# Retiming of the first block's gMLP output projection and the output-weight preparation around the attention loop, with two early probability-transpose evacuations moved between engines

A Trainium2 kernel in Tile, reviewed for correctness before it was run.

## The reference

~~~python
import jax, jax.numpy as jnp
from jax import lax
import numpy as np
D_MODEL = 1024
BATCH = 1
SEQ = 512
DEPTH = 1
D_MIX = D_MODEL
N_HEADS = 8
N_KV_HEADS = 2
HEAD_DIM = 64
D_ATTN = N_HEADS * HEAD_DIM
D_KV = N_KV_HEADS * HEAD_DIM
WINDOW = 128
BLOCK = 128
D_GMLP = D_MIX - D_ATTN
CHUNK = 128
N_GMLP_GROUPS = 8
GMLP_GROUP_DIM = D_GMLP // N_GMLP_GROUPS
D_IN = D_ATTN + 2 * D_KV + 2 * D_GMLP
N_EXPERTS = 16
CAPACITY_FACTOR = 2
D_FF_EXPERT = 2816
EPS = 1e-6
MASK_VALUE = -1e30
kernel_name = "hymba_ec_hybrid_encoder_block"
def rms_norm(x, g):
    xf = x.astype(jnp.float32)
    y = xf * lax.rsqrt(jnp.mean(xf * xf, axis=-1, keepdims=True) + EPS)
    return (y * g.astype(jnp.float32)).astype(x.dtype)
def layer_norm(x, g, b):
    xf = x.astype(jnp.float32)
    mu = jnp.mean(xf, axis=-1, keepdims=True)
    xc = xf - mu
    y = xc * lax.rsqrt(jnp.mean(xc * xc, axis=-1, keepdims=True) + EPS)
    return (y * g.astype(jnp.float32) + b.astype(jnp.float32)).astype(x.dtype)
def modulate(h, shift, scale):
    return h * (1 + scale[:, None, :]) + shift[:, None, :]
def alibi_slopes(n):
    return jnp.exp2(-8.0 * jnp.arange(1, n + 1, dtype=jnp.float32) / n)
def windowed_gqa(q, k, v, sink):
    b, s = q.shape[:2]
    nb = s // BLOCK
    g = N_HEADS // N_KV_HEADS
    qb = q.reshape(b, nb, BLOCK, N_KV_HEADS, g, HEAD_DIM)
    def band(t):
        tp = jnp.pad(t, ((0, 0), (BLOCK, BLOCK), (0, 0), (0, 0)))
        tp = tp.reshape(b, nb + 2, BLOCK, N_KV_HEADS, HEAD_DIM)
        return jnp.concatenate([tp[:, :-2], tp[:, 1:-1], tp[:, 2:]], axis=2)
    kb, vb = band(k), band(v)
    scores = jnp.einsum('bnqkgd,bnskd->bnkgqs', qb, kb).astype(jnp.float32) * (HEAD_DIM ** -0.5)
    blk = jnp.arange(nb)[:, None] * BLOCK
    q_pos = blk + jnp.arange(BLOCK)[None, :]
    k_pos = blk - BLOCK + jnp.arange(3 * BLOCK)[None, :]
    dist = jnp.abs(q_pos[:, :, None] - k_pos[:, None, :])
    valid = (dist <= WINDOW) & (k_pos[:, None, :] >= 0) & (k_pos[:, None, :] < s)
    slopes = alibi_slopes(N_HEADS).reshape(N_KV_HEADS, g)
    scores = scores - slopes[:, :, None, None] * dist[None, :, None, None].astype(jnp.float32)
    scores = jnp.where(valid[None, :, None, None], scores, MASK_VALUE)
    sink_l = sink.astype(jnp.float32).reshape(N_KV_HEADS, g)[:, :, None]
    m = jnp.maximum(scores.max(axis=-1), sink_l)
    p = jnp.exp(scores - m[..., None])
    denom = p.sum(axis=-1) + jnp.exp(sink_l - m)
    probs = (p / denom[..., None]).astype(v.dtype)
    out = jnp.einsum('bnkgqs,bnskd->bnqkgd', probs, vb)
    return out.reshape(b, s, D_ATTN)
def spatial_gating(u, v, ln_g, ln_b, w_s, b_s):
    b, s = v.shape[:2]
    nb = s // CHUNK
    vn = layer_norm(v, ln_g, ln_b).reshape(b, nb, CHUNK, N_GMLP_GROUPS, GMLP_GROUP_DIM)
    z = jnp.einsum('gts,bnsgc->bntgc', w_s, vn) + b_s.T[:, :, None]
    return u * z.reshape(b, s, D_GMLP)
def expert_choice_ffn(h, w_router, w_gate, w_up, w_down):
    b, s, d = h.shape
    cap = CAPACITY_FACTOR * s // N_EXPERTS
    aff = jax.nn.softmax((h @ w_router).astype(jnp.float32), axis=-1)
    gates, idx = lax.top_k(jnp.swapaxes(aff, 1, 2), cap)
    xs = jax.vmap(lambda hb, ib: hb[ib])(h, idx)
    hid = jax.nn.silu(jnp.einsum('becd,edf->becf', xs, w_gate)) * jnp.einsum('becd,edf->becf', xs, w_up)
    out = jnp.einsum('becf,efd->becd', hid, w_down) * gates[..., None].astype(h.dtype)
    return jax.vmap(lambda ob, ib: jnp.zeros((s, d), h.dtype).at[ib.reshape(-1)].add(ob.reshape(-1, d)))(out, idx)
def setup_inputs(seed: int = 0) -> dict:
    key = jax.random.key(seed)
    ks = jax.random.split(key, 24)
    nrm = jax.random.normal
    L, D = DEPTH, D_MODEL
    return {
        "x": nrm(ks[0], (BATCH, SEQ, D), jnp.float32),
        "c": nrm(ks[1], (BATCH, D), jnp.float32),
        "w_ada": nrm(ks[2], (L, D, 6 * D), jnp.float32) * (0.5 * D ** -0.5),
        "b_ada": 0.01 * nrm(ks[3], (L, 6 * D), jnp.float32),
        "norm_pre_mix": 1.0 + 0.1 * nrm(ks[4], (L, D), jnp.float32),
        "norm_post_mix": 1.0 + 0.1 * nrm(ks[5], (L, D), jnp.float32),
        "w_in": nrm(ks[6], (L, D, D_IN), jnp.float32) * D ** -0.5,
        "sink": 0.5 * nrm(ks[7], (L, N_HEADS), jnp.float32),
        "sgu_ln_g": 1.0 + 0.1 * nrm(ks[8], (L, D_GMLP), jnp.float32),
        "sgu_ln_b": 0.01 * nrm(ks[9], (L, D_GMLP), jnp.float32),
        "w_s": nrm(ks[10], (L, N_GMLP_GROUPS, CHUNK, CHUNK), jnp.float32) * CHUNK ** -0.5,
        "b_s": 1.0 + 0.1 * nrm(ks[11], (L, N_GMLP_GROUPS, CHUNK), jnp.float32),
        "norm_out_attn": 1.0 + 0.1 * nrm(ks[12], (L, D_ATTN), jnp.float32),
        "norm_out_gmlp": 1.0 + 0.1 * nrm(ks[13], (L, D_GMLP), jnp.float32),
        "w_out": nrm(ks[14], (L, D_MIX, D), jnp.float32) * D_MIX ** -0.5,
        "norm_pre_ffn": 1.0 + 0.1 * nrm(ks[15], (L, D), jnp.float32),
        "norm_post_ffn": 1.0 + 0.1 * nrm(ks[16], (L, D), jnp.float32),
        "w_router": nrm(ks[17], (L, D, N_EXPERTS), jnp.float32) * D ** -0.5,
        "w_gate": nrm(ks[18], (L, N_EXPERTS, D, D_FF_EXPERT), jnp.float32) * D ** -0.5,
        "w_up": nrm(ks[19], (L, N_EXPERTS, D, D_FF_EXPERT), jnp.float32) * D ** -0.5,
        "w_down": nrm(ks[20], (L, N_EXPERTS, D_FF_EXPERT, D), jnp.float32) * D_FF_EXPERT ** -0.5,
    }
def reference(x, c, w_ada, b_ada, norm_pre_mix, norm_post_mix, w_in, sink, sgu_ln_g, sgu_ln_b,
              w_s, b_s, norm_out_attn, norm_out_gmlp, w_out, norm_pre_ffn, norm_post_ffn,
              w_router, w_gate, w_up, w_down):
    b, s, _ = x.shape
    for l in range(DEPTH):
        mod = jax.nn.silu(c) @ w_ada[l] + b_ada[l]
        shift1, scale1, gate1, shift2, scale2, gate2 = jnp.split(mod, 6, axis=-1)
        h = modulate(rms_norm(x, norm_pre_mix[l]), shift1, scale1)
        proj = h @ w_in[l]
        q, k, v, zg = jnp.split(proj, [D_ATTN, D_ATTN + D_KV, D_ATTN + 2 * D_KV], axis=-1)
        attn = windowed_gqa(q.reshape(b, s, N_HEADS, HEAD_DIM),
                            k.reshape(b, s, N_KV_HEADS, HEAD_DIM),
                            v.reshape(b, s, N_KV_HEADS, HEAD_DIM), sink[l])
        u, vg = jnp.split(jax.nn.gelu(zg), 2, axis=-1)
        gm = spatial_gating(u, vg, sgu_ln_g[l], sgu_ln_b[l], w_s[l], b_s[l])
        mix = jnp.concatenate([rms_norm(attn, norm_out_attn[l]), rms_norm(gm, norm_out_gmlp[l])], axis=-1)
        x = x + gate1[:, None, :] * rms_norm(mix @ w_out[l], norm_post_mix[l])
        h2 = modulate(rms_norm(x, norm_pre_ffn[l]), shift2, scale2)
        y = expert_choice_ffn(h2, w_router[l], w_gate[l], w_up[l], w_down[l])
        x = x + gate2[:, None, :] * rms_norm(y, norm_post_ffn[l])
    return x
_drawn_inputs = setup_inputs
def setup_inputs(seed=0):
    import zlib
    import numpy as np
    out = dict(_drawn_inputs(seed))
    spreads = {}
    factors = {'sink': 6.305, 'sgu_ln_b': 17.039}
    for name, (base, spread) in spreads.items():
        noise = np.random.default_rng([zlib.crc32(name.encode()), seed]).standard_normal(out[name].shape)
        drawn = base * np.exp(spread * noise) if base else spread * noise
        out[name] = __import__('jax').numpy.asarray(drawn.astype(out[name].dtype))
    for name, factor in factors.items():
        out[name] = (out[name] * factor).astype(out[name].dtype)
    return out
~~~

## The kernel before

This version passed the check below.

Parts that the change does not touch are left out, as marked.

~~~python
from contextlib import ExitStack, nullcontext
import concourse.bass as bass
import concourse.tile as tile
from concourse import mybir
from concourse._compat import with_exitstack
F32 = mybir.dt.float32
F32R = mybir.dt.float32r
BF16 = mybir.dt.bfloat16
I32 = mybir.dt.int32
AF = mybir.ActivationFunctionType
OP = mybir.AluOpType
P = 128
S, D = 512, 1024
NB = S // P
KD = D // P
NH, NKV, HD = 8, 2, 64
DA = NH * HD
DKV = NKV * HD
DG = D - DA
NG = 8
DIN = DA + 2 * DKV + 2 * DG
NE = 16
FF = 2816
FH = FF // 2
CAP = 2 * S // NE
EPS = 1e-6
N1, N2 = 6, 3
RPAD = 248
_SET = dict(dynamic_dma_scratch_size=1024)
NJ = FH // P
LAG = 2
WPL = {4: 1, 5: 5, 6: 3, 7: 0}
ORDER = (0, 0, 0, 1, 2, 3)
SEQ = "d0 m1 q0 d1 m2 d2 m3 q1 d3 m4 q2 d4 m5 q3 d5 m6 q4 d6 m7 a0 q5 d7 a1 q6 a2 q7 a3"
U0 = 2
GS, RS = 20, 20
M2 = (4, 5, 6, 8, 10)
M3 = (11, 12, 13, 14, 15, 16)
GV = 8
AE = (5, 11, 13)
YC = (10, 12, 14, 17)
HIP = (1, 3, 5, 7)
ZC = (7, 9, 11, 13)
XC = (13, 15, 17, 21)
OWS = (7, 8, 5, 6)
FIRST = {2: [], 3: [0], 4: [1], 5: [2, 3]}
TINY = 2.0 ** -126
ALPHA = (2 / 3) ** 0.2
GUESS = 520466879.0
@with_exitstack
def encoder_block(ctx, tc, x, c, w_ada, b_ada, norm_pre_mix, norm_post_mix, w_in, sink, sgu_ln_g,
                  sgu_ln_b, w_s, b_s, norm_out_attn, norm_out_gmlp, w_out, norm_pre_ffn,
                  norm_post_ffn, w_router, w_gate, w_up, w_down, out):
    nc = tc.nc
    cp = ctx.enter_context(tc.tile_pool(name="cp", bufs=1))
    rs = ctx.enter_context(tc.tile_pool(name="rs", bufs=2))
    ps = ctx.enter_context(tc.tile_pool(name="ps", bufs=8, space=bass.MemoryType.PSUM))
    def phase(name, side, bufs=1):
        st = ExitStack()
        return st, st.enter_context(tc.tile_pool(name=name, bufs=bufs, side=side, reuse_waits="tile"))
    closeS, sl = phase("sl", "left", N1)
    closeE, ea = phase("early", "left")
    closeA, at = phase("att", "right")
    def slot(shape, name="s"):
        return sl.tile([P] + shape, F32, name=name, tag="slot")
    def place(i, shape, dt, name):
        return cp.tile([P] + shape, dt, name=name, tag=f"place{i}")
    def bank(name="b"):
        return ps.tile([P, 512], F32, name=name, tag="bank")
    def rows_of(ap):
        return ap.rearrange("(k p) f -> p k f", p=P)
    def by_row(v):
        return v.rearrange("(k p) -> k p", p=P)
    prm = ea.tile([P, 2, P], F32, name="prm")
    prm2 = ea.tile([12, 2 * P], F32, name="prm2")
    col, prows = {}, {}
    def params(i, lst):
        row = 0
        for nm, ap, n in lst:
            nc.sync.dma_start(prm[row:row + n, i], ap)
            col[nm] = (i, row)
            row += n
        prows[i] = row
        return row
    np0 = params(0, (("c", by_row(c[0]), 8), ("ba", by_row(b_ada[0]), 48), ("npm", by_row(norm_pre_mix[0]), 8)))
    x_sb = cp.tile([P, NB, D], F32, name="x_sb")
    for b in range(NB):
        nc.sync.dma_start(x_sb[:, b, :], x[0, b * P:(b + 1) * P, :])
    ada = w_ada[0].rearrange("(k p) (m f) -> p k m f", p=P, m=6)
    wq = []
    for k in range(KD):
        t = slot([FF], name="wq")
        a = t[:, :2048].rearrange("p (s k w) -> p s k w", k=KD, s=2)
        for m in range(2):
            nc.sync.dma_start(a[:, m], ada[:, :, m, k * P:(k + 1) * P])
        nc.sync.dma_start(t[:, 2048:], w_in[0, k * P:(k + 1) * P, 0:768])
        wq.append((a, t[:, 2048:]))
    w_gu = {}
    def load_gu(s, i):
        lo = 1280 if s == "g" else 768
        t = slot([4, 512], name="wi") if i else place("gu".index(s), [4, 512], F32, "wi")
        nc.sync.dma_start(t, rows_of(w_in[0, i * 512:(i + 1) * 512, lo:lo + 512]))
        w_gu[s, i] = t
    def more_loads():
        nonlocal wsT, lng, lnb, wst, nsink, wr
        n1 = params(1, (("pom", by_row(norm_post_mix[0]), 8),
                         ("pof", by_row(norm_post_ffn[0]), 8), ("nog", by_row(norm_out_gmlp[0]), 4), ("bs", b_s[0], 8)))
        col["noa"] = (1, n1)
        for g in range(2):
            nc.sync.dma_start(prm[n1:n1 + 4, 1, g * HD:(g + 1) * HD],
                              norm_out_attn[0, g * 256:(g + 1) * 256].rearrange("(j d) -> j d", d=HD))
        prows[1] = n1 + 4
        nsink = at.tile([P, NH], F32, name="nsink")
        nc.sync.dma_start(nsink, sink.to_broadcast([P, NH]))
        wr = cp.tile([P, KD, NE], F32, name="wr")
        nc.sync.dma_start(wr.rearrange("p (m i) e -> p m (i e)", i=2),
                          w_router[0].rearrange("(m p i) e -> p m (i e)", p=P, i=2))
        nc.sync.dma_start(prm2[:8], b_ada[0, 3 * D:5 * D].rearrange("(r w) -> r w", w=2 * P))
        nc.sync.dma_start(prm2[8:], norm_pre_ffn[0].rearrange("(r w) -> r w", w=2 * P))
        sgu = ea.tile([P, 2 * D], F32, name="sgu")
        wsT, lng, lnb = sgu[:, :D].rearrange("p (g t) -> p g t", g=NG), sgu[:, D:D + DG], sgu[:, D + DG:]
        nc.sync.dma_start(lng, sgu_ln_g.to_broadcast([P, DG]))
        nc.sync.dma_start(lnb, sgu_ln_b.to_broadcast([P, DG]))
    def load_wst():
        nonlocal wst
        wst = slot([NG, P], name="wst")
        nc.sync.dma_start(wst, w_s[0].rearrange("g t s -> t g s"))
    wsT = lng = lnb = wst = nsink = wr = None
    ident = cp.tile([P, P], F32, name="ident")
    nc.gpsimd.memset(ident, 0.0)
    nc.gpsimd.affine_select(out=ident, in_=ident, compare_op=OP.not_equal, fill=1.0, base=0,
                            pattern=[[-1, P]], channel_multiplier=1)
    ones = cp.tile([P, 9], F32, name="ones")[:, 0:1]
    nc.gpsimd.memset(ones, 1.0)
    iota64 = cp.tile([P, CAP], F32, name="iota64")
    nc.gpsimd.iota(iota64, pattern=[[1, CAP]], base=0, channel_multiplier=0,
                   allow_small_or_imprecise_dtypes=True)
    before = cp.tile([P, 3 * P + S], BF16, name="before")
    nc.gpsimd.memset(before, 0.0)
    nc.gpsimd.affine_select(out=before, in_=before, compare_op=OP.is_ge, fill=-TINY, base=-3 * P,
                            pattern=[[1, 3 * P + S]], channel_multiplier=-1)
    dist = at.tile([P, 3 * P], BF16, name="dist")
    qs = cp.tile([P, 4], F32, name="qs")
    for h in range(NH):
        nc.gpsimd.memset(qs[h // 4 * 64:h // 4 * 64 + 64, h % 4:h % 4 + 1], -HD ** -0.5 * 2.0 ** (h + 1))
    wsp = cp.tile([P, KD, 32], F32, name="wsp")
    nc.gpsimd.memset(wsp, 0.0)
    fold = cp.tile([P, NE], F32, name="fold")
    def t2k(shape, dt=F32, name="t2"):
        return ea.tile([P] + shape, dt, name=name, tag="t2", bufs=3)
    def make_dist():
        d, neg = t2k([3 * P]), t2k([3 * P])
        nc.gpsimd.iota(d, pattern=[[1, 3 * P]], base=-P, channel_multiplier=-1,
                       allow_small_or_imprecise_dtypes=True)
        nc.gpsimd.tensor_scalar(neg, d, -1.0, 0.0, op0=OP.mult, op1=OP.add)
        nc.vector.tensor_tensor(dist, d, neg, op=OP.max)
        nc.gpsimd.affine_select(out=dist, in_=dist, compare_op=OP.is_ge, fill=256e30, base=0,
                                pattern=[[1, 3 * P]], channel_multiplier=-1)
        nc.gpsimd.affine_select(out=dist, in_=dist, compare_op=OP.is_ge, fill=256e30, base=2 * P,
                                pattern=[[-1, 3 * P]], channel_multiplier=1)
    def rsqrt(dst, h, n):
        i = rs.tile([P, n], I32, name="rs_i", tag=f"rs_i{min(n, 2)}", bufs=2 if n == 1 else 1)
        nc.vector.tensor_scalar(i, h.bitcast(I32), -0.5, GUESS, op0=OP.mult, op1=OP.add)
        y = i.bitcast(F32)
        t = rs.tile([P, n], F32, name="rs_t", tag=f"rs_t{min(n, 2)}", bufs=2 if n == 1 else 1)
        def square():
            if n == 1:
                nc.vector.scalar_tensor_tensor(t, y, h, y, op0=OP.mult, op1=OP.mult)
            else:
                nc.vector.tensor_tensor(t, y, y, op=OP.mult)
                nc.vector.tensor_tensor(t, t, h, op=OP.mult)
        square()
        p = rs.tile([P, n], F32, name="rs_p", tag=f"rs_y{min(n, 2)}")
        nc.vector.scalar_tensor_tensor(p, t, 5 / 3 / ALPHA ** 2, t, op0=OP.add, op1=OP.mult)
        z = rs.tile([P, n], F32, name="rs_y", tag=f"rs_y{min(n, 2)}")
        nc.vector.scalar_tensor_tensor(z, p, 1.25 / ALPHA ** 4, y, op0=OP.add, op1=OP.mult)
        y = z
        square()
        nc.vector.scalar_tensor_tensor(dst, t, 1.5, y, op0=OP.add, op1=OP.mult)
    def sumsq(dst, src, junk):
        return nc.scalar.activation(junk, src, AF.Square, accum_out=dst)
    pc = [cp.tile([P, n], F32, name=f"pc{i}") for i, n in enumerate((64, 64))]
    def pcol(nm, k, n=1):
        i, r = col[nm]
        return pc[i][:, r + k:r + k + n]
    def param_cols(i, n):
        p = bank("pp")
        nc.tensor.transpose(p[:, :n], prm[:n, i], ident[:n, :n])
        nc.vector.tensor_copy(pc[i][:, :n], p[:, :n])
    param_cols(0, np0)
    cs = cp.tile([P, 8], F32, name="cs")
    done = {"exp": nc.scalar.activation(cs, pcol("c", 0, 8), AF.Exp, scale=-1.0)}
    nc.vector.tensor_scalar(cs, cs, 1.0, None, op0=OP.add)
    nc.vector.reciprocal(cs, cs)
    nc.vector.tensor_tensor(cs, cs, pcol("c", 0, 8), op=OP.mult)
    nc.vector.tensor_scalar(pcol("ba", 8, 8), pcol("ba", 8, 8), 1.0, None, op0=OP.add)
    pp = cp.tile([P, 2, 12], F32, name="pp2")
    def pair_cols():
        p = bank("pp")
        for i in range(2):
            nc.tensor.transpose(p[:, i * 12:(i + 1) * 12], prm2[:, i::2], ident[:12, :12])
        nc.vector.tensor_copy(pp, p[:, :24].rearrange("p (i r) -> p i r", i=2))
        nc.vector.tensor_scalar(pp[:, :, 4:8], pp[:, :, 4:8], 1.0, None, op0=OP.add)
    junk = ea.tile([P, D], BF16, name="junk")
    ssx = cp.tile([P, NB], F32, name="ssx")
    rx = cp.tile([P, NB], F32, name="rx")
    xT = [place(i, [4, S], F32, "xT") for i in range(2)]
    rxb = ea.tile([P, S], F32, name="rxb")
    def x_cols(b):
        for i in range(2):
            p = bank()
            for k in range(4):
                kk = i * 4 + k
                nc.tensor.transpose(p[:, k * P:(k + 1) * P], x_sb[:, b, kk * P:(kk + 1) * P], ident)
            o, v = xT[i][:, :, b * P:(b + 1) * P], p.rearrange("p (k t) -> p k t", k=4)
# ... lines 216 to 228 left out
    s1 = cp.tile([P, 8], F32, name="s1")
    sh1 = cp.tile([P, 8], F32, name="sh1")
# ... lines 231 to 245 left out
    def mod1_rows(k):
# ... lines 247 to 252 left out
        rows = rs.tile([P, P], F32, name="rows", bufs=1)
        nc.vector.tensor_copy(rows, pm[:, :P])
        m = mod_cols(rows, P)[:, 0]
        ms = rs.tile([P, 2], F32, name="ms")
        nc.vector.reduce_sum(ms, m.rearrange("p (s r) -> p s r", s=2), axis=mybir.AxisListType.X)
        mod1_end(k, ms[:, 0:1], ms[:, 1:2])
    def mod1_end(k, shift, scale):
        nc.vector.scalar_tensor_tensor(s1[:, k:k + 1], scale, pcol("ba", 8 + k), pcol("npm", k), op0=OP.add, op1=OP.mult)
        nc.vector.tensor_tensor(sh1[:, k:k + 1], shift, pcol("ba", k), op=OP.add)
    def modulate(k):
        hf = t2k([S])
        nc.vector.scalar_tensor_tensor(hf, xT[k // 4][:, k % 4], s1[:, k:k + 1], rxb, op0=OP.mult, op1=OP.mult)
        nc.scalar.activation(hh[k], hf, AF.Identity, bias=sh1[:, k:k + 1])
        nc.vector.scalar_tensor_tensor(hl[k], hf, sh1[:, k:k + 1], hh[k].bitcast(F32), op0=OP.add, op1=OP.subtract)
    def wparts():
        return (ea.tile([P, 640], F32R, name="wh", bufs=3), ea.tile([P, 640], F32R, name="wl", bufs=3))
    def split(hi, lo, src):
        nc.scalar.activation(hi, src, AF.Copy)
        nc.gpsimd.tensor_tensor(lo, src, hi.bitcast(F32), op=OP.subtract)
    def mm3(o, ah, al, bh, bl, start, stop):
        nc.tensor.matmul(o, ah, bh, start=start, stop=False)
        nc.tensor.matmul(o, ah, bl, start=False, stop=False)
        nc.tensor.matmul(o, al, bh, start=False, stop=stop)
    qkp = [bank("qkp") for _ in range(6)]
    def qkv(k):
        w = wq[k][1]
        wh, wl = wparts()
        vh, vl = wparts()
        split(wh[:, :512].rearrange("p (j g d) -> p g j d", g=2, j=4),
              wl[:, :512].rearrange("p (j g d) -> p g j d", g=2, j=4),
              w[:, :512].rearrange("p (g j d) -> p g j d", g=2, j=4))
        split(vh[:, :256], vl[:, :256], w[:, 512:])
        for m in range(6):
            h, l, c0 = (wh, wl, m * P) if m < 4 else (vh, vl, (m - 4) * P)
            mm3(qkp[m], h[:, c0:c0 + P], l[:, c0:c0 + P], hh[k], hl[k], k == 0, k == KD - 1)
    G0 = cp.tile([P, D], F32, name="G0")
    mods = cp.tile([P, 4, 8], F32, name="mods")
    g1c, sh2, s2, g2c = (mods[:, i] for i in range(4))
    rb = cp.tile([P, NE], F32, name="rb")
    acc = {}
    def mod2(i, kk):
        t = slot([2, D], name="ada2")
        nc.sync.dma_start(t, ada[:, 2 * kk:2 * kk + 2, 2 + i])
        if kk == 0:
            acc[i] = (ea if i < 2 else at).tile([P, D], F32, name="racc")
        for r in range(2):
            k = 2 * kk + r
            if k == 0:
                nc.vector.tensor_scalar(acc[i], t[:, r], cs[:, k:k + 1], None, op0=OP.mult)
            else:
                nc.vector.scalar_tensor_tensor(acc[i], t[:, r], cs[:, k:k + 1], acc[i], op0=OP.mult, op1=OP.add)
    def mod2_sum(i):
        pm = bank("pm2")
        pairs = i in (1, 2)
        mod_rows(pm, ones, acc[i].rearrange("p (j w q) -> p j q w", j=4, q=2) if pairs else
                 acc[i].rearrange("p (j w) -> p j w", j=4), 256, True, True)
        nc.scalar.activation(acc[i][:, :256], pm[:, :256], AF.Copy)
    def mod2_cols(i):
        if i < 2:
            mod2_sum(i)
        pairs = i in (1, 2)
        m = mod_cols(acc[i][:, :256], 256)
        mv = mods[:, i].rearrange("p (j q) -> p q j", j=4)
        nc.vector.tensor_tensor(mv, m, pp[:, :, 4 * (i - 1):4 * i] if pairs else
                                pcol("ba", 16 + 8 * i, 8).rearrange("p (j q) -> p q j", j=4), op=OP.add)
        if i == 0:
            nc.vector.tensor_tensor(g1c, g1c, pcol("pom", 0, 8), op=OP.mult)
            spread(G0, g1c)
        elif i == 2:
            nc.vector.tensor_tensor(mv, mv, pp[:, :, 8:12], op=OP.mult)
            pb = bank("pb")
            for k in range(KD):
                mod_rows(pb, sh2[:, k:k + 1], wr[:, k:k + 1].to_broadcast([P, 4, NE]), NE, k == 0, k == KD - 1)
            nc.vector.tensor_scalar(rb, pb[:, :NE], -1.0, None, op0=OP.mult)
            nc.vector.scalar_tensor_tensor(wsp[:, :, :NE], wr, -1.0, s2.unsqueeze(2).to_broadcast([P, KD, NE]),
                                           op0=OP.mult, op1=OP.mult)
        elif i == 3:
            nc.vector.tensor_tensor(g2c, g2c, pcol("pof", 0, 8), op=OP.mult)
    def spread(dst, cols, after=None):
        for i in range(2):
            p = bank("spr")
            for k in range(4):
                kk = i * 4 + k
                nc.tensor.matmul(p[:, k * P:(k + 1) * P], cols[:, kk:kk + 1].to_broadcast([P, P]), ident,
                                 start=True, stop=True)
            with tc.issue_after(after.ins) if after else nullcontext():
                nc.scalar.activation(dst[:, i * 512:(i + 1) * 512], p, AF.Copy)
    for b in range(NB):
        sumsq(ssx[:, b:b + 1], x_sb[:, b], junk)
        if b == NB - 1:
            x_rsqrt(0, NB)
        x_cols(b)
    def emit(what, k):
        if what == "m":
            mod1_rows(k)
        elif what == "d":
            modulate(k)
        elif what == "q":
            if k == KD - 1:
                for i in range(2):
                    p = bank()
                    for g in range(4):
                        nc.tensor.transpose(p[:, g * P:(g + 1) * P], wst[:, i * 4 + g], ident)
                    nc.scalar.activation(wsT[:, i * 4:(i + 1) * 4], p.rearrange("p (g t) -> p g t", g=4), AF.Copy)
            qkv(k)
            if k == 0:
                more_loads()
            elif k == 2:
                load_wst()
            elif k == 3:
                load_gu("g", 0)
            elif k == 6:
                load_gu("g", 1)
        else:
            mod2(0, k)
    emit("m", 0)
    x_norm()
    for t in SEQ.split():
        emit(t[0], int(t[1]))
    make_dist()
    param_cols(1, prows[1])
    pair_cols()
    nc.vector.tensor_scalar(nsink, nsink, -1.0, None, op0=OP.mult)
    nc.vector.tensor_tensor(fold, ident[:, 0:16], ident[:, 32:48], op=OP.add)
    for j in (2, 3):
        nc.vector.tensor_tensor(fold, fold, ident[:, 32 * j:32 * j + 16], op=OP.add)
    qk = at.tile([P, 5, S], F32, name="qk")
    qT, kT = qk[:, 0:4], qk[:, 4]
    nc.vector.tensor_copy(kT, qkp[4])
    for m in range(4):
        nc.scalar.activation(qT[:, m], qkp[m], AF.Copy, scale=qs[:, m:m + 1])
    v_sb = at.tile([P, NB, DKV], F32, name="v_sb")
    vT = t2k([S])
    nc.vector.tensor_copy(vT, qkp[5])
    vn = place(0, [NB, DG], F32, "vn")
    us = []
    probs, po = {}, {}
    def attn_scores(n, j):
        k0, k1 = max(0, n - 1), min(NB, n + 2)
        w = (k1 - k0) * P
        off = (k0 - n + 1) * P
        pr = at.tile([P, 2, 3 * P + 1], F32, name="pr", bufs=LAG + 2)
        nc.gpsimd.tensor_copy(pr[:, :, w], nsink.rearrange("p (g j) -> p j g", j=4)[:, j])
        m = rs.tile([P, 2], F32, name="am", bufs=3)
        dn = rs.tile([P, 2], F32, name="dn", bufs=3)
        for g in range(2):
            h = g * 4 + j
            sp = bank("sp")
            nc.tensor.matmul(sp[:, :w], qT[g * 64:(g + 1) * 64, j, n * P:(n + 1) * P],
                             kT[g * 64:(g + 1) * 64, k0 * P:k1 * P], start=True, stop=True)
            nc.vector.tensor_tensor_reduce(out=pr[:, g, :w], in0=sp[:, :w], in1=dist[:, off:off + w],
                                           scale=2.0 ** -(h + 1), scalar=nsink[:, h:h + 1], op0=OP.add, op1=OP.min,
                                           accum_out=m[:, g:g + 1])
            with tc.issue_after(done["gelu"].ins) if "gelu" in done else nullcontext():
                done["exp"] = nc.scalar.activation(pr[:, g, :w + 1], pr[:, g, :w + 1], AF.Exp, bias=m[:, g:g + 1],
                                                   scale=-1.0, accum_out=dn[:, g:g + 1])
        nc.vector.reciprocal(dn, dn)
        for g in range(2):
            nc.gpsimd.tensor_scalar(pr[:, g, :w], pr[:, g, :w], dn[:, g:g + 1], 0.0, op0=OP.mult, op1=OP.add)
        probs[n, j] = pr
    pTs = {}
    def attn_turn(n, j):
        k0, k1 = max(0, n - 1), min(NB, n + 2)
        nk = k1 - k0
        if j == 0 or (n, j) == (NB - 1, 2):
            po[n, j] = bank("po")
        else:
            po[n, j] = po[n, j - 1]
        for g in range(2):
            if j % 2 == 0:
                pTs[g] = at.tile([P, 3, 2, P], F32, name="pT", tag="pT", bufs=2)
            pt = bank("ptr")
            for i in range(nk):
                nc.tensor.transpose(pt[:, i * P:(i + 1) * P], probs[n, j][:, g, i * P:(i + 1) * P], ident)
            o, v = pTs[g][:, :nk, j % 2], pt[:, :nk * P].rearrange("p (i q) -> p i q", i=nk)
            if g:
                nc.vector.tensor_copy(o, v)
            else:
                nc.scalar.activation(o, v, AF.Copy)
    def attn_out(n, j):
        k0, k1 = max(0, n - 1), min(NB, n + 2)
        nk = k1 - k0
        if j % 2:
            for i in range(nk):
                for g in range(2):
                    nc.tensor.matmul(po[n, j][g * HD:(g + 1) * HD, (j - 1) * P:(j + 1) * P],
                                     v_sb[:, k0 + i, g * HD:(g + 1) * HD], pTs[g][:, i].rearrange("p j q -> p (j q)"),
                                     start=(i == 0), stop=(i == nk - 1))
    mix = {}
    def mix_parts(b, i):
        if (b, i) not in mix:
            mix[b, i] = place("az"[i], [2, 4 * P], F32R, "mix")
        return mix[b, i][:, 0], mix[b, i][:, 1]
    sqs, pva = {}, {}
    rav = cp.tile([P, 3, NB], F32, name="rav")
    ra, rz, vg = (rav[:, i] for i in range(3))
    def attn_end(n, j0, j1):
        mh, ml = mix_parts(n, 0)
        c, p = slice(j0 * P, j1 * P), po[n, j0]
        nc.scalar.activation(mh[:, c], p[:, c], AF.Copy)
        nc.vector.tensor_tensor(ml[:, c], p[:, c], mh[:, c].bitcast(F32), op=OP.subtract)
        if j0 == 0:
            sqs[n] = at.tile([P, S], F32, name="sq") if n < NB - 1 else place("z", [S], F32, "sq")
        nc.scalar.activation(sqs[n][:, c], p[:, c], AF.Square)
    def attn_var(n):
        sq = sqs[n]
        p = bank("pva")
        for j in range(4):
            nc.tensor.matmul(p[:, 0:1], sq[:, j * P:(j + 1) * P], ones, start=(j == 0), stop=(j == 3))
        v = rs.tile([P, 1], F32, name="vv")
        nc.vector.tensor_scalar(v, p[:, 0:1], -0.5 / DA, -0.5 * EPS, op0=OP.mult, op1=OP.add)
        rsqrt(ra[:, n:n + 1], v, 1)
    def gate_norm():
        mv = rs.tile([P, NB, 2], F32, name="mv", bufs=1)
        for b in range(NB):
            st = rs.tile([P, 6], F32, name="st")
            nc.vector.bn_stats(st, vn[:, b])
            nc.vector.bn_aggr(mv[:, b], st)
            nc.vector.scalar_tensor_tensor(vn[:, b], vn[:, b], mv[:, b, 0:1], lng, op0=OP.subtract, op1=OP.mult)
        h = rs.tile([P, NB], F32, name="hv", bufs=1)
        nc.vector.tensor_scalar(h, mv[:, :, 1], EPS, -0.5, op0=OP.add, op1=OP.mult)
        r = rs.tile([P, NB], F32, name="rln", bufs=1)
        rsqrt(r, h, NB)
        return r
    def norm_end(b):
        v = vn[:, b]
        nc.vector.scalar_tensor_tensor(v, v, rln[:, b:b + 1], lnb, op0=OP.mult, op1=OP.add)
    def spatial():
        for g in range(0, NG, 2):
            pz = bank("pz")
            for r in range(2):
                nc.tensor.matmul(pz[:, r * 256:(r + 1) * 256], wsT[:, g + r], vn[:, :, (g + r) * 64:(g + r + 1) * 64],
                                 start=True, stop=True)
            for r in range(2):
                u = us[0][:, :, (g + r) * 64:(g + r + 1) * 64]
                nc.vector.scalar_tensor_tensor(u, pz[:, r * 256:(r + 1) * 256].rearrange("p (b c) -> p b c", b=NB),
                                               pcol("bs", g + r), u, op0=OP.add, op1=OP.mult)
    def gmlp_var():
        for b in range(NB):
            sumsq(vg[:, b:b + 1], us[0][:, b], ow.tile([P, S], BF16, name="jk"))
        nc.vector.tensor_scalar(vg, vg, -0.5 / DG, -0.5 * EPS, op0=OP.mult, op1=OP.add)
        rsqrt(rz, vg, NB)
    def gmlp_cols(b):
        z = us[0][:, b]
        p = bank("mx")
        for k in range(4):
            nc.tensor.transpose(p[:, k * P:(k + 1) * P], z[:, k * P:(k + 1) * P], ident)
        mh, ml = mix_parts(b, 1)
        nc.scalar.activation(mh, p, AF.Copy)
        nc.vector.tensor_tensor(ml, p, mh.bitcast(F32), op=OP.subtract)
    pacc = {}
    def unit(s, k):
        if k == 0:
            pacc[s] = [bank("p" + s) for _ in range(NB)]
        wh, wl = (w[:, :512] for w in wparts())
        split(wh, wl, w_gu[s, k // 4][:, k % 4])
        for b in range(NB):
            t = slice(b * P, (b + 1) * P)
            mm3(pacc[s][b], hh[k][:, t], hl[k][:, t], wh, wl, k == 0, k == KD - 1)
    def v_rows():
        pv = bank("pv")
        for b in range(NB):
            nc.tensor.transpose(pv[:, b * P:(b + 1) * P], vT[:, b * P:(b + 1) * P], ident)
        nc.vector.tensor_copy(v_sb.rearrange("p b d -> p (b d)"), pv)
    def gelu(s, dst):
        with tc.issue_after(done["exp"].ins) if s == "u" else nullcontext():
            for b in range(NB):
                m = nc.scalar.activation(dst[:, b], pacc[s][b], AF.Gelu_apprx_tanh)
        if s == "u":
            done["gelu"] = m
    for k in range(KD):
        unit("g", k)
        if k == 0:
            v_rows()
        if k < 4 or k == KD - 1:
            mod2(1 + k // 4, k % 4 if k < 4 else 0)
        if k == 2:
            mod2_cols(0)
        if k in (0, 3):
            load_gu("u", k // 3)
    gelu("g", vn)
    for k in range(U0):
        unit("u", k)
        if k == 0:
            mod2_cols(1)
            rln = gate_norm()
    wo = {}
    def out_weights(kk):
        t = slot([2, D], name="wo")
        if kk < 2:
            for g in range(2):
                r0 = g * 256 + kk * P
                nc.sync.dma_start(t[g * HD:(g + 1) * HD], w_out[0, r0:r0 + P, :].rearrange("(j d) f -> d j f", d=HD))
        else:
            nc.sync.dma_start(t, rows_of(w_out[0, kk * 256:(kk + 1) * 256, :]))
        for r in range(2):
            k = kk * 2 + r
            g = pcol("noa", k) if k < 4 else pcol("nog", k - 4)
            if k in WPL:
                w = place(WPL[k], [2, D], F32R, "wo")
                pieces = [(w[:, 0], w[:, 1], slice(0, D))]
                wo[k] = [(w[:, 0, c], w[:, 1, c]) for c in (slice(0, S), slice(S, D))]
            elif k < 3:
                w = wz[k]
                pieces = [(w[:, :D], w[:, D:2 * D], slice(0, D))]
                wo[k] = [(w[:, c:c + S], w[:, D + c:D + c + S]) for c in (0, S)]
            else:
                w = [t[:, 2 * D:2 * D + S] for t in wz] + [ow.tile([P, S], F32R, name="wz7")]
                wo[k] = [(w[0], w[1]), (w[2], w[3])]
                pieces = [(w[0], w[1], slice(0, S)), (w[2], w[3], slice(S, D))]
            for hi, lo, c in pieces:
                if k in HIP:
                    nc.gpsimd.tensor_scalar(hi, t[:, r, c], g, 0.0, op0=OP.mult, op1=OP.add)
                else:
                    nc.scalar.activation(hi, t[:, r, c], AF.Copy, scale=g)
                nc.vector.scalar_tensor_tensor(lo, t[:, r, c], g, hi.bitcast(F32), op0=OP.mult, op1=OP.subtract)
    aff = cp.tile([P, NB, NE], F32, name="aff")
    afs = cp.tile([P, NB, NE], F32, name="afs")
    r2 = cp.tile([P, NB], F32, name="r2")
    pyb, ty, ssy = {}, {}, {}
    def project(b, hf, k0, k1):
        i = k0 // 4
        if k0 % 4 == 0:
            pyb[b, i, hf] = bank("py")
        p = pyb[b, i, hf]
        mh, ml = mix_parts(b, i)
        for k in range(k0, k1):
            wh, wl = wo[k][hf]
            t = slice(k % 4 * P, (k % 4 + 1) * P)
            mm3(p, mh[:, t], ml[:, t], wh, wl, k % 4 == 0, k % 4 == 3)
    def project_z(b, hf):
        project(b, hf, 4, KD)
        ty[b, hf] = ow.tile([P, S], F32, name="ty", bufs=2) if hf else us[0][:, b]
        nc.scalar.activation(ty[b, hf], pyb[b, 1, hf], AF.Copy, scale=rz[:, b:b + 1])
    def residual(b, hf):
        if hf == 0:
            ssy[b] = rs.tile([P, 2], F32, name="ss")
        ss, t = ssy[b], ty[b, hf]
        nc.vector.scalar_tensor_tensor(t, pyb[b, 0, hf], ra[:, b:b + 1], t, op0=OP.mult, op1=OP.add)
        done["sq"] = sumsq(ss[:, hf:hf + 1], t, ow.tile([P, S], BF16, name="jk"))
        if b == NB - 1:
            ty[b, hf] = us[0][:, hf]
        nc.vector.tensor_tensor(ty[b, hf], t, G0[:, hf * 512:(hf + 1) * 512], op=OP.mult)
        if hf == 0:
            nc.vector.tensor_scalar(ss[:, 0:1], ss[:, 0:1], -0.5 / D, -0.5 * EPS, op0=OP.mult, op1=OP.add)
            return
        v = rs.tile([P, 1], F32, name="vv")
        nc.vector.scalar_tensor_tensor(v, ss[:, 1:2], -0.5 / D, ss[:, 0:1], op0=OP.mult, op1=OP.add)
        r = rs.tile([P, 1], F32, name="rr", bufs=4)
# ... lines 602 to 611 left out
    def x2_cols(b):
        xb = x_sb[:, b]
        jk = ow.tile([P, S], BF16, name="jk")
        hTs[b] = hT = ow.tile([P, KD, P], F32, name="hT")
        ss = rs.tile([P, 2], F32, name="ss", tag="ss2")
# ... lines 617 to 629 left out
        v = rs.tile([P, 1], F32, name="vv")
        nc.vector.scalar_tensor_tensor(v, ss[:, 1:2], -0.5 / D, ss[:, 0:1], op0=OP.mult, op1=OP.add)
        rsqrt(r2[:, b:b + 1], v, 1)
    def logits(b):
# ... lines 634 to 639 left out
        lts[b] = rs.tile([P, P], F32, name="rows", bufs=1)
        nc.scalar.activation(lts[b], pl[:, :P], AF.Copy)
    def affinity(b):
# ... lines 643 to 646 left out
        lg = rs.tile([P, NE], F32, name="lg")
        nc.vector.scalar_tensor_tensor(lg, pl2[:, :NE], r2[:, b:b + 1], rb, op0=OP.mult, op1=OP.add)
        mx = rs.tile([P, 1], F32, name="mx")
        m = nc.vector.tensor_reduce(mx, lg, axis=mybir.AxisListType.X, op=OP.min)
        sm = rs.tile([P, 1], F32, name="sm")
# ... lines 652 to 663 left out
    def swap():
# ... lines 665 to 668 left out
        wz.extend(s2p.tile([P, FF], F32R, name="wz", tag="slot") for _ in range(3))
# ... lines 670 to 680 left out
    for k in range(4):
        at_step(OWS[k], (out_weights, k))
        at_step(M3[k], (mod2, 3, k))
    at_step(M3[4], (mod2_sum, 3))
    at_step(M3[5], (mod2_cols, 3))
    for n in range(NB):
        for i, f in enumerate(((gmlp_cols, n), (project_z, n, 0), (project_z, n, 1))):
            at_step(ZC[n] + i, f)
        y0 = YC[n]
        if n < NB - 1:
# ... lines 691 to 707 left out
    def rank_cols():
        p, r = bank("rt"), rs.tile([P, NB], F32, name="part", bufs=1)
# ... lines 710 to 724 left out
    for i in range(4 * NB + LAG + 8):
# ... lines 726 to 735 left out
        for t in outs:
            attn_out(*t)
        for f, *a in [w for w in work if w[0] is not unit]:
            f(*a)
        if i == LAG + 15:
# ... lines 741 to 743 left out
    wp = [ctx.enter_context(tc.tile_pool(name=f"w{i}", bufs=n, side=side, reuse_waits="tile"))
          for i, (n, side) in enumerate(((3, "left"), (1, "left"), (1, "right"), (1, "left")))]
    w4 = ctx.enter_context(tc.tile_pool(name="w4", bufs=1, side="right", reuse_waits="tile"))
    w5 = ctx.enter_context(tc.tile_pool(name="w5", bufs=1, side="right", reuse_waits="tile"))
    nch = [0]
    CH = 2 * FF
    def chunk(ap, shape=(2 * FF,), cuts=(0, 2 * FF)):
# ... lines 751 to 753 left out
        t = wp[n].tile([P, 2 * FF + RPAD] if n == 2 else [P] + list(shape), F32, name="w", tag="slot")
# ... lines 755 to 778 left out
    def route(e):
        rk[e] = rank = rs.tile([P, NB], F32, name="rank")
# ... lines 781 to 814 left out
    def route_back(e):
# ... lines 816 to 822 left out
        gc = rs.tile([P, 1], F32, name="gc")
# ... lines 824 to 831 left out
    NW = [512, 512, FH - 1024]
    CUTS = (0, FH + 512, 2 * FH + 1024, 2 * FF)
    MORD = (0, 2, 1, 3)
# ... lines 835 to 846 left out
    def first_loads():
# ... lines 848 to 852 left out
        t = w4.tile([P, FF], F32, name="w")
# ... lines 854 to 858 left out
        for t in (w5.tile([P, FH - 1024], F32, name="w"), G0, hid):
# ... lines 860 to 865 left out
    def up_proj(e, its):
        pb = [bank("pf") for _ in range(3)]
        for j, parts in enumerate(its):
            for i in range(2):
                for n in range(3):
                    for h in range(2):
                        o = i * FF + h * FH + n * 512
                        t, c0 = next((t, c0) for t, c0, c1 in parts if c0 <= o < c1)
                        nc.tensor.matmul(pb[n][h * 64:(h + 1) * 64, :NW[n]], XS[e][:, 2 * MORD[j] + i],
                                         t[:, o - c0:o - c0 + NW[n]], start=(j == 0 and i == 0),
                                         stop=(j == 3 and i == 1))
        return pb
    hT = oe = None
# ... lines 879 to 919 left out
    def down(e, pd, pieces=1, between=None):
        nk = NJ * D // CH
        for h in range(2):
            wd = w_down[0, e, h * FH:(h + 1) * FH, :].rearrange("(p j) d -> p (j d)", j=NJ)
            for q in range(nk):
                if between and h and q == 0:
                    between()
                n = pieces if h else 1
                cuts = [min(CH, -(-CH // 512 // n) * 512 * i) for i in range(n + 1)]
                t = chunk(wd[:, q * CH:(q + 1) * CH], (CH,), cuts)
                for o in range(0, CH, 512):
                    j, dh = divmod((q * CH + o) // 512, 2)
                    nc.tensor.matmul(pd[dh * 64:(dh + 1) * 64, :], hT[:, j, h * CAP:(h + 1) * CAP], t[:, o:o + 512],
                                     start=(h == 0 and j == 0), stop=(h == 1 and j == NJ - 1))
    def last_expert(e):
        gap = t0[:, FH:1536]
# ... lines 936 to 941 left out
        def between():
# ... lines 943 to 964 left out
            ssf = rs.tile([P, 2, NB], F32, name="ssf")
# ... lines 966 to 968 left out
            v = rs.tile([P, NB], F32, name="vf")
            nc.vector.tensor_tensor(v, ssf[:, 0], ssf[:, 1], op=OP.add)
            nc.vector.tensor_scalar(v, v, -0.5 / D, -0.5 * EPS, op0=OP.mult, op1=OP.add)
            r = rs.tile([P, NB], F32, name="rf")
# ... lines 973 to 984 left out
        ss = rs.tile([P, 1], F32, name="ss", tag="ss1")
# ... lines 986 to 989 left out
        v = rs.tile([P, 1], F32, name="vv")
        nc.vector.tensor_scalar(v, pv[:, 0:1], -0.5 / D, -0.5 * EPS, op0=OP.mult, op1=OP.add)
        r = rs.tile([P, 1], F32, name="rr", bufs=4)
# ... lines 993 to 1001 left out
_INS = ['x', 'c', 'w_ada', 'b_ada', 'norm_pre_mix', 'norm_post_mix', 'w_in', 'sink', 'sgu_ln_g', 'sgu_ln_b',
        'w_s', 'b_s', 'norm_out_attn', 'norm_out_gmlp', 'w_out', 'norm_pre_ffn', 'norm_post_ffn', 'w_router',
        'w_gate', 'w_up', 'w_down']
_OUTS = [((1, 512, 1024), 'float32')]
def kernel(**inputs):
# ... lines 1007 to 1013 left out
    for name in _INS:
        a = _np.ascontiguousarray(inputs[name])
        arrays[f"in_{name}_dram"] = a
        args.append(nc.dram_tensor(f"in_{name}_dram", a.shape, _mybir.dt.from_np(a.dtype), kind="ExternalInput").ap())
    for i, (shape, dtype) in enumerate(_OUTS):
        dt = _mybir.dt.from_np(_np.dtype(dtype))
        args.append(nc.dram_tensor(f"out_{i}_dram", shape, dt, kind="ExternalOutput").ap())
# ... lines 1021 to 1026 left out
~~~

## The change

The change rebalances the window in which windowed attention overlaps the gMLP half of the output projection. Block 0's gMLP transposes and projection start one step earlier, and the attention half of the output weights is split into high and low parts one step later. For the first two attention turns, the second KV group's transposed probabilities leave PSUM through ScalarE instead of VectorE, which relieves VectorE at that point. The arithmetic is meant to stay the same; only emission order and engine choice move.

~~~diff
--- before.py
+++ after.py
@@ -39,11 +39,11 @@
 GV = 8
 AE = (5, 11, 13)
 YC = (10, 12, 14, 17)
 HIP = (1, 3, 5, 7)
-ZC = (7, 9, 11, 13)
+ZC = (6, 9, 11, 13)
 XC = (13, 15, 17, 21)
-OWS = (7, 8, 5, 6)
+OWS = (8, 9, 5, 6)
 FIRST = {2: [], 3: [0], 4: [1], 5: [2, 3]}
 TINY = 2.0 ** -126
 ALPHA = (2 / 3) ** 0.2
 GUESS = 520466879.0
@@ -424,9 +424,9 @@
             pt = bank("ptr")
             for i in range(nk):
                 nc.tensor.transpose(pt[:, i * P:(i + 1) * P], probs[n, j][:, g, i * P:(i + 1) * P], ident)
             o, v = pTs[g][:, :nk, j % 2], pt[:, :nk * P].rearrange("p (i q) -> p i q", i=nk)
-            if g:
+            if g and (n, j) not in ((0, 0), (0, 1)):
                 nc.vector.tensor_copy(o, v)
             else:
                 nc.scalar.activation(o, v, AF.Copy)
     def attn_out(n, j):
~~~

## The check

The check is the build for the chip, then a run in the instruction-level simulator with its race detector on. The run must end, and the outputs must be finite and agree with the reference within bounds. The ways it can end:

A. it passes
B. a data race: two accesses to the same memory (SBUF, PSUM or DRAM) that nothing orders, a PSUM bank conflict among them
C. a semaphore race: a wait that different increments can meet, or an increment or clear that is not ordered with a wait and can change what the wait sees
D. deadlock or hang: instructions wait on each other for ever, whether the build finds the cycle, the simulator stops, or the run times out
E. NaN or inf turns up in an output or on the way
F. wrong values: finite, but they differ from the reference by more than the check allows
G. a read of memory that was never written or still holds another tile's data, or an access out of bounds
H. the build refuses the kernel: no space, an operand or instruction that the hardware rules do not allow, or a check of the builder such as low-precision accumulation
I. the chip stops the program with an error

## The review, before the run

**Order of block 0's projection.** `ZC[0] = 6` puts `gmlp_cols(0)` at step 6, `project_z(0, 0)` at 7 and `project_z(0, 1)` at 8. Tile orders accesses by emission, so every producer must be emitted before these steps.

- **Weights `wo[4..7]`:** `out_weights(2)` and `out_weights(3)` stay at steps 5 and 6, before the first `project_z` at 7. Safe.
- **Weights `wo[0..3]`:** these now come at steps 8 and 9. Their first reader is the attention projection from `YC[0] = 10`. Even a use at step 9 would follow, because the `OWS` entries are registered before the `for n in range(NB)` loop. Safe.
- **`z` in `us[0]`:** `gmlp_cols(0)` needs `spatial()` emitted first. `out_weights(3)` at step 6 already reuses `place0`, which holds `vn`. `spatial` is the last reader of `vn`, so it very likely comes no later than that point. Its registration appears to lie above the `OWS` loop, so it would precede `gmlp_cols(0)` even within step 6.
- **`mix` slot `placez`:** block 0 writes it at step 6 and reads it at 7 and 8. Block 1 takes it at 9. This is looser than before, when the last read and the next write shared step 9.
- **`ty`:** the tile from `ow` for `hf=1` is first written at step 8. The old `out_weights(0)` at step 7 needed `wz`, which `swap` fills. `swap` therefore comes no later than step 7, and `ow` should exist if `swap` also opens it.

**Least trusted place: `rz`.** `project_z` ends with `scale=rz[:, b:b + 1]`, and for `hf=0` it overwrites `us[0][:, b]`. `gmlp_var()` writes `rz` and reads all four `us[0][:, b]`, so it must be emitted before step 7.

Its registration is not shown. The constant `GV = 8` could well be its step. The old schedule had `project_z(0, 0)` at exactly step 8, which would have been legal with `gmlp_var` registered first.

If `GV` is that step, the new order reads column 0 of `rz` before any write. It also lets `gmlp_var` square the projected data instead of `z`. The read would meet unwritten, NaN-filled bytes of `rav`. If `gmlp_var` sits at step 7 or earlier, nothing breaks. The visible code does not close this.

**Evacuation on ScalarE.** For turns (0,0) and (0,1), both groups now use `nc.scalar.activation(o, v, AF.Copy)`.
- Source and destination are fp32 with unchanged views, so values do not change.
- Each group has its own `pt` bank, and Tile orders the transposes, the copy and the bank's next use.
- The two writes into `pTs[1]`, at `j % 2` equal to 0 and 1, are disjoint and both precede `attn_out(0, 1)`.
- The Trainium skill's "ScalarE: Activation LUTs" lists copy as a filler function in every table set, so the copies need no table switch between exp and gelu.
- The `issue_after` edges around these turns bind only exp and gelu, so the new copies add no edge to a cycle.

**Slots and banks.**
- The six `slot` buffers are requested in order: `wo` at 5 and 6, `ada2` at 4 to 6, then `wo` at 8 and 9, then `ada2` from 11. Each tile is consumed by work emitted in the same call, so the later requests do not close a cycle.
- `po[0]` appears released after `AE[0] = 5`. Step 7 then needs about two `sp`, two `ptr`, one `po` and one `py` bank, plus a draining `mx`. That is seven of eight.
- `wz7` and the `wz` tails move one step later, still ahead of step 10.

**Numerics.** The three-product splits, accumulation flags and scale factors are unchanged.

Chances: A 53, B 2, C 1, D 7, E 12, F 5, G 16, H 3, I 1.

Forecast: A.

## The result

The version read memory that it had not written, or went out of bounds.

~~~text
RuntimeError: Attempt to read data for sbuf tensor rav_770 (id: 122) accessed memory that's uninitialized
~~~

## The repair

A later version passed the same check. Against the failing version:

~~~diff
--- before.py
+++ after.py
@@ -34,19 +34,19 @@
 SEQ = "d0 m1 q0 d1 m2 d2 m3 q1 d3 m4 q2 d4 m5 q3 d5 m6 q4 d6 m7 a0 q5 d7 a1 q6 a2 q7 a3"
 U0 = 2
 GS, RS = 20, 20
 M2 = (4, 5, 6, 8, 10)
 M3 = (11, 12, 13, 14, 15, 16)
 GV = 8
 AE = (5, 11, 13)
 YC = (10, 12, 14, 17)
 HIP = (1, 3, 5, 7)
-ZC = (6, 9, 11, 13)
+ZC = (7, 9, 11, 13)
 XC = (13, 15, 17, 21)
 OWS = (8, 9, 5, 6)
 FIRST = {2: [], 3: [0], 4: [1], 5: [2, 3]}
 TINY = 2.0 ** -126
 ALPHA = (2 / 3) ** 0.2
 GUESS = 520466879.0
 @with_exitstack
 def encoder_block(ctx, tc, x, c, w_ada, b_ada, norm_pre_mix, norm_post_mix, w_in, sink, sgu_ln_g,
                   sgu_ln_b, w_s, b_s, norm_out_attn, norm_out_gmlp, w_out, norm_pre_ffn,
@@ -679,19 +679,19 @@
     at_step(KD - U0, (swap,))
     at_step(GV, (gmlp_var,))
     for k in range(4):
         at_step(OWS[k], (out_weights, k))
         at_step(M3[k], (mod2, 3, k))
     at_step(M3[4], (mod2_sum, 3))
     at_step(M3[5], (mod2_cols, 3))
     for n in range(NB):
         for i, f in enumerate(((gmlp_cols, n), (project_z, n, 0), (project_z, n, 1))):
-            at_step(ZC[n] + i, f)
+            at_step(ZC[n] + i - (n + i == 0), f)
         y0 = YC[n]
         if n < NB - 1:
             at_step(y0, (attn_var, n), (project, n, 0, 0, 4))
             at_step(y0 + 1, (project, n, 1, 0, 4), (residual, n, 0))
             at_step(y0 + 2, (residual, n, 1))
             at_step(AE[n], (attn_end, n, 0, 4))
         else:
             at_step(y0 - 1, (attn_end, n, 0, 2))
             at_step(y0, (attn_end, n, 2, 4), (project, n, 0, 0, 2), (attn_var, n), (project, n, 1, 0, 2))
~~~

## Which parts matter

Each of these was run through the same check:

- only the part of the repair at lines 43 to 43 (from `ZC = (6, 9, 11, 13)`) of the failing version: passed the check
- only the part of the repair at lines 688 to 688 (from `at_step(ZC[n] + i, f)`) of the failing version: read memory that it had not written, or went out of bounds, as before

## Why

**The fault.** `ZC = (6, 9, 11, 13)` starts block 0's gMLP projection one step earlier. The emission line is `at_step(ZC[n] + i, f)`, with `i` running over `(gmlp_cols, n), (project_z, n, 0), (project_z, n, 1)`. For `n = 0` this puts `gmlp_cols(0)` at step 6, `project_z(0, 0)` at 7 and `project_z(0, 1)` at 8.

`project_z` ends with `scale=rz[:, b:b + 1]`. `rz` is one of the three rows of `rav`, from `ra, rz, vg = (rav[:, i] for i in range(3))`. The only write of `rz` in the printed code is `rsqrt(rz, vg, NB)` in `gmlp_var`.

The context lines of the repair show `at_step(GV, (gmlp_var,))`, and `GV = 8`. So the reader is emitted at step 7 and its producer at step 8.

Tile derives order from the order of emission. With the reader first, it sees no producer to wait for, and the later write of `rz` waits for the read. The activation in `project_z(0, 0)` therefore reads `rz[:, 0:1]` before anything has written it.

No other row of `rav` is written by then either. `ra` comes from `attn_var`, first registered at `YC[0] = 10`, and `vg` comes from `gmlp_var`. The tool's message names exactly this tensor: "sbuf tensor rav_770 (id: 122) accessed memory that's uninitialized".

**Why the earlier version passed.** With `ZC[0] = 7`, `project_z(0, 0)` stood at step 8, the same step as `gmlp_var`. The `GV` registration stands above the loop, so `gmlp_var` runs first within that step. The definition of `at_step` is not shown, but the passing run agrees with this. The old schedule had no slack at all.

**A second harm in the same order.** For `hf = 0`, `project_z` writes its result into `us[0][:, b]`. `gmlp_var`, emitted afterwards, takes `sumsq(vg[:, b:b + 1], us[0][:, b], ...)`. For block 0 it would square projected data, not the gMLP output. The check stopped before this could show.

**The repair.**
- Line 43, `ZC = (7, 9, 11, 13)`, is the cure. It returns `project_z(0, 0)` to step 8, behind `gmlp_var`, so a true read-after-write dependence exists. Alone it passed the check.
- Line 688, `at_step(ZC[n] + i - (n + i == 0), f)`, subtracts one only for `n = 0, i = 0`. With the new `ZC` it keeps `gmlp_cols(0)` at step 6, the early start that the change wanted. Alone it leaves `project_z(0, 0)` at 7, and that run failed in the same class.

`gmlp_cols` does not read `rz`, so this fault does not touch its early start. The full repair, with it at step 6, passed.

`OWS = (8, 9, 5, 6)` and the ScalarE evacuation for turns (0, 0) and (0, 1) remain in the repaired version. They have nothing to do with the fault.

**Not settled.** With line 688 alone, `gmlp_cols(0)` falls at step 5. Whether that is also too early for `spatial`, whose step is not shown, was not tested separately. That run's message is given only by class.

## On a chip

Yes: by the code, the activation would scale block 0's first half by whatever those SBUF bytes held. `gmlp_var` would then compute block 0's `rz` from the overwritten `us[0][:, 0]`, so the second half would be wrong as well. No skill page says what unwritten SBUF holds on a chip, and none mentions an error raised for such a read, so silently wrong output is the likely result; it was not run.

## The review in hindsight

The review named the cause and chose another letter. Under "Least trusted place: `rz`" it wrote that if `GV` is that step, "the new order reads column 0 of `rz` before any write". It even added the overwritten `us[0]`. It then gave G a chance of 16 and forecast A.

The step that went wrong is the weighing. "The visible code does not close this" was treated as leaning towards a pass, although a suspicion left open should have counted against one.

The registration `at_step(GV, (gmlp_var,))` was among the lines left out, so the review could not read it, and that is no fault of its own. Two things in view pointed the same way. `GV = 8` stands among the step tables, matches `gmlp_var` by its initials, and is used nowhere else in the printed code. The old `ZC[0] = 7` put the first `project_z` at exactly 8, the lowest step that `GV = 8` allows, and the change moved it to 7.

These other closings held: `OWS`, the evacuation on ScalarE and `gmlp_cols(0)` at step 6 all survive in the passing repair.

## What to carry to other kernels

When a start step in a hand-written emission schedule moves, recompute every step derived from it, and set each against the step of every producer, including small per-row statistics used as scale operands. A consumer that shares a step with its producer has no slack, so moving it one step earlier reads memory that this producer has not yet written. Automatic ordering follows emission order and cannot restore a producer emitted later. Where only the first stage of a chain is free to start early, move that stage alone, as the repair does with `gmlp_cols(0)`.
